# A change to a kernel

A Trainium2 kernel in raw Bass. Each change is traced through the code before it is run; then its result is given, and at the end why.

## The inputs

From the reference program:

~~~python
D_MODEL = 2048
BATCH = 1
SEQ = 512
DEPTH = 1
CHUNK = 64
HEAD_DIM = 64
EPS = 1e-5
A_Q_HEADS = 16
A_KV_HEADS = 4
A_GROUP = A_Q_HEADS // A_KV_HEADS
A_WINDOW = 128
A_PREV_CHUNKS = A_WINDOW // CHUNK - 1
A_WIDTH = A_Q_HEADS * HEAD_DIM
A_KV_WIDTH = A_KV_HEADS * HEAD_DIM
B_HEADS = 16
B_PREV_CHUNKS = 8
B_REL_CLIP = 256
B_WIDTH = B_HEADS * HEAD_DIM
IN_WIDTH = A_WIDTH + 2 * A_KV_WIDTH + 3 * B_WIDTH
D_FF = 4 * D_MODEL
NEG_INF = -1e30
kernel_name = "gated_chunk_hybrid_swa_relbias_encoder"
_drawn_inputs = setup_inputs
def setup_inputs(seed: int = 0) -> dict:
    key = jax.random.key(seed)
    ks = jax.random.split(key, 16)
    f32 = jnp.float32
    def w(k, shape, fan_in):
        return jax.random.normal(k, shape, f32) * (fan_in ** -0.5)
    return {
        "x": jax.random.normal(ks[0], (BATCH, SEQ, D_MODEL), f32),
        "norm_mix_g": 1.0 + 0.05 * jax.random.normal(ks[1], (DEPTH, D_MODEL), f32),
        "w_in": w(ks[2], (DEPTH, D_MODEL, IN_WIDTH), D_MODEL),
        "a_sinks": 0.5 * jax.random.normal(ks[3], (DEPTH, A_KV_HEADS, A_GROUP), f32),
        "b_rel_bias": 0.1 * jax.random.normal(ks[4], (DEPTH, B_HEADS, 2 * B_REL_CLIP + 1), f32),
        "w_branch_a": w(ks[5], (DEPTH, A_WIDTH, D_MODEL), A_WIDTH),
        "w_branch_b": w(ks[6], (DEPTH, B_WIDTH, D_MODEL), B_WIDTH),
        "w_gate": w(ks[7], (DEPTH, D_MODEL, 2 * D_MODEL), D_MODEL),
        "w_out": w(ks[8], (DEPTH, D_MODEL, D_MODEL), D_MODEL),
        "norm_mlp_g": 1.0 + 0.05 * jax.random.normal(ks[9], (DEPTH, D_MODEL), f32),
        "w_mlp_in": w(ks[10], (DEPTH, D_MODEL, D_FF), D_MODEL),
        "w_mlp_out": w(ks[11], (DEPTH, D_FF, D_MODEL), D_FF),
        "norm_final_g": 1.0 + 0.05 * jax.random.normal(ks[12], (D_MODEL,), f32),
    }
def setup_inputs(seed=0):
    import zlib
    import numpy as np
    out = dict(_drawn_inputs(seed))
    spreads = {}
    factors = {'norm_mix_g': 4.055, 'a_sinks': 52.776, 'b_rel_bias': 8.0, 'norm_mlp_g': 2.921}
    for name, (base, spread) in spreads.items():
        noise = np.random.default_rng([zlib.crc32(name.encode()), seed]).standard_normal(out[name].shape)
        drawn = base * np.exp(spread * noise) if base else spread * noise
        out[name] = __import__('jax').numpy.asarray(drawn.astype(out[name].dtype))
    for name, factor in factors.items():
        out[name] = (out[name] * factor).astype(out[name].dtype)
    return out
~~~

## The kernel

This version passes the check below. Parts that the changes do not touch are left out, as marked.

~~~python
from contextlib import ExitStack
import numpy as np
import concourse.bass as bass
from concourse import mybir
F32 = mybir.dt.float32
F32R = mybir.dt.float32r
ALU = mybir.AluOpType
ACT = mybir.ActivationFunctionType
AX = mybir.AxisListType
P = 128
D = 2048
SEQ = 512
CHUNK = 64
DH = 64
A_HEADS, A_KV, B_HEADS = 16, 4, 16
HEADS = A_HEADS + B_HEADS
A_WIDTH, A_KVW, B_WIDTH = A_HEADS * DH, A_KV * DH, B_HEADS * DH
REL = 256
D_FF = 4 * D
EPS = 1e-5
MASKED = -1e30
LOWEST = -3.0e38
KB = D // P
TT = SEQ // P
CB = 256
KU = 4
QC = 512
LAND, SPLIT = 4, 2
FC = D_FF // D
CB_CHUNK = D // CB
STRIP = 512
REL_ROW = 640
BLOCKS = ([("k", "a", 0), ("v", "a", 0), ("q", "a", 0), ("q", "a", 1), ("k", "b", 0), ("q", "a", 2),
# ... lines 34 to 40 left out
SCORES_AT = [13 + 2 * k for k in range(16)] + [46, 48, 51, 53, 56, 59, 62, 65, 68, 71, 74, 76, 78, 81, 83, 85]
TURN_AT = [n + 1 for n in SCORES_AT]
PV_AT = [n + 2 for n in SCORES_AT]
PV_AT[28] = 81
def block_no(kind, mixer, index):
    return BLOCKS.index((kind, mixer, index))
def ready_count(c):
    return sum(kind != "g" for kind, _, _ in BLOCKS[:c + 1])
def slot_of(mixer, g):
    return 1 if mixer == "a" else g % 2
def head_tiles(h):
    out, at = [], 0
    for t in range(TT):
        first = max(0, t - 1) if h < A_HEADS else 0
        n = (t - first + 1) * P
        if h < A_HEADS:
            bank, col = ((4, 0), (4, P), (5, 0), (5, 2 * P))[t]
        else:
            bank, col = ((4, 0), (4, P), (5, 0), (6, 0))[t]
        out.append((first, n, bank, col, at))
        at += n
    return out
def bank_end(h, t):
    tiles = head_tiles(h)
    return max(i for i in range(TT) if tiles[i][2] == tiles[t][2]) + 1
PV_BANK = 7
PROBS = sum(n for _, n, _, _, _ in head_tiles(HEADS - 1))
def build(nc, x, w_in, a_sinks, b_rel_bias, w_branch_a, w_branch_b, w_gate, w_out,
          w_mlp_in, w_mlp_out, norm_final_g, norm_gains, identity_in, alibi_in, out):
    rel_rows = nc.dram_tensor("rel_rows", (B_HEADS, REL_ROW), F32, kind="Internal").ap()
    x_tiles = x[0].rearrange("(t p) d -> p t d", p=P)
    out_tiles = out[0].rearrange("(t p) d -> p t d", p=P)
    def rows(w):
        return w[0].rearrange("(k p) n -> p k n", p=P)
    win, wga, wba, wbb = rows(w_in), rows(w_gate), rows(w_branch_a), rows(w_branch_b)
    wout, wup, wdown = rows(w_out), rows(w_mlp_in), rows(w_mlp_out)
    with ExitStack() as ctx:
        def sb(name, shape, dt=F32, into=ctx):
            return into.enter_context(nc.sbuf_tensor(name, shape, dt))
        def sem(name):
            return ctx.enter_context(nc.semaphore(name))
        bank = ctx.enter_context(nc.psum_tensor("bank", [P, 8, 512], F32))
        landing = sb("landing", [P, LAND, 1024])
        w_hi = sb("w_hi", [P, SPLIT, 1024], F32R)
        w_lo = sb("w_lo", [P, SPLIT, 1024], F32R)
        stream = sb("stream", [P, TT * D])
        xn_hi = sb("xn_hi", [P, KB, SEQ], F32R)
        xn_lo = sb("xn_lo", [P, KB, SEQ], F32R)
        side = sb("side", [P, 4096])
# ... lines 90 to 93 left out
        stat = sb("stat", [P, 6, TT])
# ... lines 95 to 112 left out
        at_hi = sb("at_hi", [P, KB, SEQ], F32R)
        at_lo = sb("at_lo", [P, KB, SEQ], F32R)
        gain_row = sb("gain_row", [P, D])
        x_tok = stream[:].rearrange("p (t d) -> p t d", t=TT)
# ... lines 117 to 125 left out
        def v_part(s, part):
            return v_parts[:, s, :, :, part * DH:(part + 1) * DH].rearrange("p t h d -> p (t h) d")
# ... lines 128 to 147 left out
        squared = sem("squared")
        others_squared = sem("others_squared")
        stat_step = sem("stat_step")
        var_ready = sem("var_ready")
        ones_ready = sem("ones_ready")
        root_ready = sem("root_ready")
        diagonal_ready = sem("diagonal_ready")
        row_made = sem("row_made")
        row_ready = sem("row_ready")
        turned = sem("turned")
        norm_hi = sem("norm_hi")
        norm_lo = sem("norm_lo")
        scaled_ready = sem("scaled_ready")
        unit_landed = [sem(f"unit_landed{s}") for s in range(LAND)]
        unit_hi = sem("unit_hi")
        unit_lo = sem("unit_lo")
        unit_used = sem("unit_used")
# ... lines 165 to 189 left out
        gain3_landed = sem("gain3_landed")
        tile_done = sem("tile_done")
        tile_added = sem("tile_added")
        relu_done = sem("relu_done")
        sq_done = sem("sq_done")
        hidden_hi = sem("hidden_hi")
        hidden_lo = sem("hidden_lo")
        final_ready = sem("final_ready")
        stored = sem("stored")
        B2 = UNITS1 // 4
        LOOP2, PER2 = 3, 6
        B2_END = B2 + LOOP2 * PER2
        B3 = B2_END + 2
        B4 = B3 + 8
        N_BLOCKS1 = len(BLOCKS)
        NBR = D // CB
        SQUARED_X = 4 * 2
        FIRST_PAIRS, PAIRS = (4, 6, 0, 2, 0, 2, 4, 6), (0, 2, 4, 6, 0, 2, 4, 6)
        ROUND = 4 * (TT - 1)
        SPREAD_BANK = 6
        def quad_of(phase3, q):
            return 4 * ((q + 1) % 2) if phase3 else 4 * (q % 2)
        def turned_bank(i, second):
            return quad_of(True, i // 4) + i % 4 if second else 2 + i % 6
        block = ctx.enter_context(nc.Block())
        @block.sync
        def _(sp):
            def load(b, u, src, width):
                s = u % LAND
                if not (isinstance(b, int) and b == 0):
                    sp.wait_ge(unit_lo, 4 * b + (u - LAND + 1))
                dst = landing[:, s, :].rearrange("p (k n) -> p k n", n=width)
                sp.dma_start(dst, src).then_inc(unit_landed[s], 16)
            def load_block(b, w, col, units=4):
                for u in range(units):
                    load(b, u, w[:, KU * u:KU * (u + 1), bass.ds(col, CB)], CB)
            def strip(h):
                if h >= 2:
                    sp.wait_ge(biased, TT * (h - 1))
                if h < A_HEADS:
                    sp.dma_start(strips[:, h % 2, 0:2 * P], alibi_in[h]).then_inc(strip_landed[h % 2], 16)
                else:
                    if h == A_HEADS:
                        sp.wait_ge(rel_stored, 16)
                    row = bass.AP(rel_rows.tensor, (h - A_HEADS) * REL_ROW, [[1, P], [1, STRIP]])
                    sp.dma_start(strips[:, h % 2, :], row).then_inc(strip_landed[h % 2], 16)
            def load_x(g):
                cols = slice(g * QC, (g + 1) * QC)
                sp.dma_start(x_tok[:, :, cols], x_tiles[:, :, cols]).then_inc(x_landed[g], 16)
# ... lines 239 to 259 left out
            def load_branches(b, nb):
                for u in range(2):
                    load(b, u, wba[:, KU * u:KU * (u + 1), bass.ds(nb * CB, CB)], CB)
                for u in range(2):
                    load(b, 2 + u, wbb[:, KU * u:KU * (u + 1), bass.ds(nb * CB, CB)], CB)
# ... lines 265 to 272 left out
            for q in range(4):
                for u in range(8):
                    cols = slice(q * QC, (q + 1) * QC)
                    load(B3 + 2 * q + u // 4, u % 4, wout[:, 2 * u:2 * u + 2, cols], QC)
                    if u == 5:
                        for r in ((0, 1) if q == 0 else (q + 1,) if q < 3 else ()):
                            if r < 2:
                                sp.wait_ge(merged, NBR)
                            else:
                                sp.wait_ge(tile_added, TT * (r - 1))
                            sp.dma_start(x_again[:, r % 2], x_tiles[:, :, r * QC:(r + 1) * QC])\
                                .then_inc(x2_landed[r % 2], 16)
            def load_up(b, col):
                for j in range(CB_CHUNK):
                    load_block(b + j, wup, col + j * CB)
            def load_down(b, k):
                for q in range(4):
                    for u in range(8):
                        load(b + 2 * q + u // 4, u % 4,
                             wdown[:, bass.ds(k + 2 * u, 2), q * QC:(q + 1) * QC], QC)
            load_up(B4, 0)
            sp.dma_start(gain_row[:], norm_final_g.rearrange("(o d) -> o d", o=1).partition_broadcast(P))\
                .then_inc(gain3_landed, 16)
            with sp.Fori(0, FC - 1) as f:
                load_down(f * 16 + (B4 + 8), f * KB)
                load_up(f * 16 + (B4 + 16), f * D + D)
            last = B4 + 16 * (FC - 1) + 8
            load_down(last, KB * (FC - 1))
            for u in range(8):
                load(last + 8 + u // 4, u % 4, wdown[:, KB * (FC - 1) + 2 * u:KB * (FC - 1) + 2 * u + 2, 3 * QC:], QC)
            for t in range(TT):
                for half in range(2):
                    sp.wait_ge(final_ready, 4 * t + 2 * half + 2)
                    cols = slice(half * D // 2, (half + 1) * D // 2)
                    sp.dma_start(out_tiles[:, t, cols], x_tok[:, t, cols]).then_inc(stored, 16)
            sp.wait_ge(stored, 16 * 2 * TT)
        @block.scalar
        def _(act):
            def split(b, u):
                s = u % SPLIT
                act.wait_ge(unit_landed[u % LAND], 16 * b + 16)
                if not (isinstance(b, int) and 4 * b + u < SPLIT):
                    act.wait_ge(unit_used, 4 * b + (u - SPLIT + 1))
                nc.scalar.activation(w_hi[:, s, :], landing[:, u % LAND, :], ACT.Copy).then_inc(unit_hi, 1)
            def norm_block(i, second, x_hi):
                act.wait_ge(turned, KB * second + i + 1)
                nc.scalar.activation(x_hi[:, i, :], bank[:, turned_bank(i, second), :], ACT.Copy,
                                     scale=gains[:, second, i:i + 1]).then_inc(norm_hi, 1)
            def roots(t0, t1, count):
                act.wait_ge(var_ready, count)
                nc.scalar.activation(stat[:, 2, t0:t1], stat[:, 1, t0:t1], ACT.Sqrt).then_inc(root_ready, 1)
            def rms_to_all(count):
                act.wait_ge(row_made, count)
                nc.scalar.activation(rms_row[:], bank[:, SPREAD_BANK, :], ACT.Copy).then_inc(row_ready, 1)
            def evacuate(c):
                kind, mixer, i = BLOCKS[c]
# ... lines 329 to 344 left out
            def exponentials(h):
                act.wait_ge(max_ready, h + 1)
                if h < A_HEADS:
                    nc.scalar.activation(sink_exp[:], neg_max[:], ACT.Exp, bias=sinks[:, h:h + 1])
                for t, (_, n, _, _, at) in enumerate(head_tiles(h)):
                    nc.scalar.activation(probs[:, at:at + n], probs[:, at:at + n], ACT.Exp,
                                         bias=neg_max[:, t:t + 1], accum_out=row_sum[:, t:t + 1])\
                        .then_inc(exp_done, 1)
            def turned_probs(h):
                for t, (first, n, bk, col, _) in enumerate(head_tiles(h)):
                    act.wait_ge(pt_done, TT * h + bank_end(h, t))
                    nc.scalar.activation(pt_hi[:, t, first * P:first * P + n], bank[:, bk, col:col + n], ACT.Copy)\
                        .then_inc(pt_hi_done, 1)
            def attended(h):
                act.wait_ge(pv_done, h + 1)
                o = (h % 2) * DH
                if h >= 2:
                    act.wait_ge(att_ready, h - 1)
                nc.scalar.activation(from_v_lo[o:o + DH, :], bank[DH:P, PV_BANK, :], ACT.Copy)\
                    .then_inc(att_lo, 1)
            def stage(n):
                if n in PV_AT:
                    attended(PV_AT.index(n))
                if n in SCORES_AT:
                    exponentials(SCORES_AT.index(n))
                if n in TURN_AT:
                    turned_probs(TURN_AT.index(n))
                if n % KU == 0:
                    evacuate(n // KU - 1)
# ... lines 374 to 404 left out
            def outputs_hi(groups):
                for g in groups:
                    if g == KB // 2 - 1:
                        act.wait_ge(att_ready, HEADS)
                    nc.scalar.activation(at_hi[:, 2 * g:2 * g + 2, :], feat[:, 2 * g:2 * g + 2, :], ACT.Copy)\
                        .then_inc(at_hi_done, 1)
# ... lines 411 to 415 left out
            def gates(s, m, nb):
                act.wait_ge(scaled_ready, 2 * nb + (m + 1 + N_BLOCKS1 - 4))
                nc.scalar.activation(gate[:, s, m], gate[:, s, m], ACT.Sigmoid).then_inc(gate_ready, 1)
# ... lines 419 to 438 left out
            def merged_part(nb):
                act.wait_ge(merged, nb + 1)
                nc.scalar.activation(xn_hi[:, 2 * nb:2 * nb + 2, :], feat[:, 2 * nb:2 * nb + 2, :], ACT.Copy)\
                    .then_inc(merged_hi, 1)
            merged_part(0)
            split(B2_END, 2)
            merged_part(1)
            split(B2_END, 3)
            merged_part(2)
            for u in range(4):
                split(B2_END + 1, u)
                merged_part(3 + u)
            def sum_squares(q, t):
                unused = at_lo[:, TT * q + t, :]
                nc.scalar.activation(unused, x_tok[:, t, q * QC:(q + 1) * QC], ACT.Square,
                                     accum_out=squares[:, t, q:q + 1]).then_inc(squared, 1)
            def out_quarter(b, first_tile, prev, extra=None):
                for u in range(8):
                    split(b + u // 4, u % 4)
                    if u == 1 and extra is not None:
                        extra()
                    if u == 2 and prev is not None:
                        for t in range(TT):
                            act.wait_ge(tile_added, first_tile + t + 1)
                            sum_squares(prev, t)
                    if u in (5, 6) and prev is not None:
                        for i in (0, 1):
                            norm_block(4 * prev + 2 * (u - 5) + i, 1, at_hi)
            def last_tiles(first_tile, t0, t1, count):
                for t in range(t0, t1):
                    act.wait_ge(tile_added, first_tile + 3 * TT + t + 1)
                    sum_squares(3, t)
                roots(t0, t1, count)
            out_quarter(B3, 0, None, lambda: merged_part(NBR - 1))
            for q in range(1, 4):
                out_quarter(B3 + 2 * q, TT * (q - 1), q - 1)
            split(B4, 0)
            split(B4, 1)
# ... lines 477 to 481 left out
            rms_to_all(2)
            def hidden(j, count):
                act.wait_ge(relu_done, count + 1)
                nc.scalar.activation(xn_hi[:, 2 * j:2 * j + 2, :].rearrange("p b n -> p (b n)"), relu_z, ACT.Square)\
                    .then_inc(hidden_hi, 1)
            def up(b, count, started):
                for j in range(1 if started else 0, CB_CHUNK):
                    for u in range(4):
                        split(b + j, u)
                        if u == 1 and j:
                            hidden(j - 1, count + (j - 1))
            def down(b, count):
                for q in range(4):
                    for u in range(8):
                        split(b + 2 * q + u // 4, u % 4)
                        if q == 0 and u == 1:
                            hidden(CB_CHUNK - 1, count + (CB_CHUNK - 1))
            up(B4, 0, True)
            with act.Fori(0, FC - 1) as f:
                down(f * 16 + (B4 + 8), f * CB_CHUNK)
                up(f * 16 + (B4 + 16), f * CB_CHUNK + CB_CHUNK, False)
            last = B4 + 16 * (FC - 1) + 8
            tiles_before = 4 * TT + 4 * TT * (FC - 1)
            for q in range(5):
                for u in range(8):
                    split(last + 2 * q + u // 4, u % 4)
                    if q == 0 and u == 1:
                        hidden(CB_CHUNK - 1, CB_CHUNK * FC - 1)
                    if 0 < q < 4 and u == 2:
                        for t in range(TT):
                            act.wait_ge(tile_added, tiles_before + TT * (q - 1) + t + 1)
                            sum_squares(q - 1, t)
                    if q == 4 and u == 2:
                        last_tiles(tiles_before, 0, 2, 3)
            last_tiles(tiles_before, 2, 4, 4)
        @block.vector
        def _(dve):
            steps = [0]
            def step(ins):
                steps[0] += 1
                ins.then_inc(stat_step, 1)
                dve.wait_ge(stat_step, steps[0])
            def split(b, u):
                s = u % SPLIT
                dve.wait_ge(unit_hi, 4 * b + (u + 1))
                nc.vector.tensor_tensor(w_lo[:, s, :], landing[:, u % LAND, :], w_hi[:, s, :].bitcast(F32),
                                        ALU.subtract).then_inc(unit_lo, 1)
            def inverse_rms(t0, t1, squares_count, roots_count):
                dve.wait_ge(squared, squares_count)
                total, v, root, r, a, c = (stat[:, k, t0:t1] for k in range(6))
                step(nc.vector.tensor_reduce(total, squares[:, t0:t1, :], AX.X, ALU.add))
                nc.vector.tensor_scalar(v, total, 1.0 / D, EPS, ALU.mult, ALU.add).then_inc(var_ready, 1)
                dve.wait_ge(root_ready, roots_count)
                step(nc.vector.reciprocal(r, root))
                step(nc.vector.tensor_tensor(a, r, r, ALU.mult))
                step(nc.vector.tensor_tensor(c, a, v, ALU.mult))
                step(nc.vector.tensor_scalar(a, c, -0.5, 1.5, ALU.mult, ALU.add))
                step(nc.vector.tensor_tensor(c, r, a, ALU.mult))
                return c
            def to_rows(t_inverse):
                shape = [P, TT, P]
                nc.vector.tensor_tensor(rms_diagonal, identity[:].unsqueeze(1).broadcast_to(shape),
                                        t_inverse.unsqueeze(2).broadcast_to(shape), ALU.mult)\
                    .then_inc(diagonal_ready, 1)
            def norm_block(i, second, x_hi, x_lo):
                dve.wait_ge(norm_hi, KB * second + i + 1)
                nc.vector.scalar_tensor_tensor(out=x_lo[:, i, :], in0=bank[:, turned_bank(i, second), :],
                                               scalar=gains[:, second, i:i + 1], in1=x_hi[:, i, :].bitcast(F32),
                                               op0=ALU.mult, op1=ALU.subtract).then_inc(norm_lo, 1)
            def by_token(blocks):
                return rms_row[:].unsqueeze(1).broadcast_to([P, blocks, SEQ])
            def scale(dst, t, g, inverse, gain, done):
                cols = slice(g * QC, (g + 1) * QC)
                nc.vector.scalar_tensor_tensor(out=dst[:, cols], in0=x_tok[:, t, cols], scalar=inverse,
                                               in1=gain[:, cols], op0=ALU.mult, op1=ALU.mult).then_inc(done, 1)
            def scale_block(c):
                kind, mixer, i = BLOCKS[c]
                dve.wait_ge(unit_used, KU * (c + 1))
                if c == 0:
                    dve.wait_ge(row_ready, 1)
                    dve.wait_ge(rel_stored, 16)
                pair = bank[:, 2 * (c % 2):2 * (c % 2) + 2, :]
                if ready_count(c - 1) and (kind != "g" or i == 1):
                    dve.wait_ge(proj_ready, ready_count(c - 1))
                if kind == "g":
                    ins = nc.vector.tensor_tensor(gate[:, i, "ab".index(mixer)], pair, by_token(2), ALU.mult)
                elif kind == "k":
                    ins = nc.vector.tensor_tensor(scaled[:, 0:2, :], pair, by_token(2), ALU.mult)
                elif kind == "v":
                    ins = nc.vector.tensor_tensor(
                        scaled[:, 0:2, :].rearrange("p b (t n) -> p (b t) n", t=2),
                        pair.rearrange("p b (t n) -> p (b t) n", t=2),
                        stat[:, 5, :].unsqueeze(2).broadcast_to([P, TT, CB]), ALU.mult)
                elif mixer == "b":
                    ins = nc.vector.scalar_tensor_tensor(out=scaled[:, 0:2, :], in0=pair, scalar=DH ** -0.5,
                                                         in1=by_token(2), op0=ALU.mult, op1=ALU.mult)
                else:
                    r = (i % 2) * DH
                    for hh in range(4):
                        src = bank[(hh % 2) * DH:(hh % 2 + 1) * DH, 2 * (c % 2) + hh // 2, :]
                        ins = nc.vector.scalar_tensor_tensor(
                            out=scaled[r:r + DH, hh, :], in0=src, scalar=DH ** -0.5,
                            in1=rms_row[r:r + DH, :], op0=ALU.mult, op1=ALU.mult)
                ins.then_inc(scaled_ready, 1)
            def block_lo(c):
                if BLOCKS[c][0] == "g":
                    return
                dve.wait_ge(proj_hi, ready_count(c))
                src, hi, lo = block_parts(c)
                nc.vector.tensor_tensor(lo, src, hi.bitcast(F32), ALU.subtract).then_inc(proj_ready, 1)
# ... lines 592 to 612 left out
            def attended(h):
                dve.wait_ge(att_lo, h + 1)
                o = (h % 2) * DH
                nc.vector.tensor_tensor(feat[o:o + DH, h // 2, :], bank[0:DH, PV_BANK, :],
                                        from_v_lo[o:o + DH, :], ALU.add).then_inc(att_ready, 1)
# ... lines 618 to 630 left out
            def turned_probs(h):
                for t, (first, n, bk, col, _) in enumerate(head_tiles(h)):
                    dve.wait_ge(pt_hi_done, TT * h + bank_end(h, t))
                    nc.vector.tensor_tensor(pt_lo[:, t, first * P:first * P + n], bank[:, bk, col:col + n],
                                            pt_hi[:, t, first * P:first * P + n].bitcast(F32), ALU.subtract)\
                        .then_inc(pt_lo_done, 1)
# ... lines 637 to 694 left out
            def scaled_a(b, s, nb):
                dve.wait_ge(unit_used, 4 * b + 2)
                dve.wait_ge(gate_ready, 2 * nb + 2)
                nc.vector.tensor_tensor(feat[:, bass.ds(2 * nb, 2), :], gate[:, s, 0], bank[:, 0:2, :], ALU.mult)\
                    .then_inc(branch_a, 1)
            def merge_b(b, s, nb):
                dve.wait_ge(unit_used, 4 * b + 4)
                nc.vector.tensor_tensor(gate[:, s, 1], gate[:, s, 1], bank[:, 2:4, :], ALU.mult)\
                    .then_inc(branch_b, 1)
                dve.wait_ge(branch_a, nb + 1)
                dve.wait_ge(branch_b, nb + 1)
                nc.vector.tensor_tensor(feat[:, bass.ds(2 * nb, 2), :], feat[:, bass.ds(2 * nb, 2), :],
                                        gate[:, s, 1], ALU.add).then_inc(merged, 1)
            def gate_logits(b, s, m, nb):
                dve.wait_ge(unit_used, 4 * b + 4)
                dve.wait_ge(merged, nb - 1)
                nc.vector.tensor_tensor(gate[:, s, m], bank[:, 2 * m:2 * m + 2, :], by_token(2), ALU.mult)\
                    .then_inc(scaled_ready, 1)
# ... lines 713 to 736 left out
            def merged_part(nb):
                dve.wait_ge(merged_hi, nb + 1)
                nc.vector.tensor_tensor(xn_lo[:, 2 * nb:2 * nb + 2, :], feat[:, 2 * nb:2 * nb + 2, :],
                                        xn_hi[:, 2 * nb:2 * nb + 2, :].bitcast(F32), ALU.subtract)\
                    .then_inc(merged_lo, 1)
# ... lines 742 to 754 left out
            def tile_complete(k, tiles, before, b):
                if k < tiles - 1:
                    dve.wait_ge(tile_done, before + (k + 1))
                else:
                    dve.wait_ge(unit_used, 4 * b + 8)
            def residual(q, t, before, b):
                tile_complete(t, TT, before, b)
                add_tile(q, t)
            def add_tile(q, t):
                dst = x_tok[:, t, q * QC:(q + 1) * QC]
                nc.vector.tensor_tensor(dst, dst, bank[:, quad_of(False, q) + t, :], ALU.add)\
                    .then_inc(tile_added, 1)
            def residual3(q):
                dve.wait_ge(x2_landed[q % 2], 16 * (q // 2 + 1))
                for t in range(TT):
                    tile_complete(t, TT, (TT - 1) * q, B3 + 2 * q)
                    nc.vector.tensor_tensor(x_tok[:, t, q * QC:(q + 1) * QC], x_again[:, q % 2, t, :],
                                            bank[:, quad_of(True, q) + t, :], ALU.add).then_inc(tile_added, 1)
# ... lines 773 to 793 left out
            def hidden(b, j, pair, count):
                dve.wait_ge(unit_used, 4 * b + 4)
                if j == 0:
                    dve.wait_ge(row_ready, 2)
                relu_pair, square_pair = (buf.rearrange("p (b n) -> p b n", b=2) for buf in (relu_z, relu_sq))
                nc.vector.scalar_tensor_tensor(out=relu_pair, in0=bank[:, pair:pair + 2, :], scalar=0.0,
                                               in1=by_token(2), op0=ALU.max, op1=ALU.mult).then_inc(relu_done, 1)
                dve.wait_ge(relu_done, count + 1)
                nc.vector.tensor_tensor(square_pair, relu_pair, relu_pair, ALU.mult).then_inc(sq_done, 1)
                dve.wait_ge(sq_done, count + 1)
                dve.wait_ge(hidden_hi, count + 1)
                nc.vector.tensor_tensor(xn_lo[:, 2 * j:2 * j + 2, :], square_pair,
                                        xn_hi[:, 2 * j:2 * j + 2, :].bitcast(F32), ALU.subtract)\
                    .then_inc(hidden_lo, 1)
            def up(b, count, started, before):
                for j in range(1 if started else 0, CB_CHUNK):
                    for u in range(4):
                        split(b + j, u)
                        if u == 1 and j:
                            hidden(b + j - 1, j - 1, (FIRST_PAIRS if started else PAIRS)[j - 1], count + (j - 1))
                        if u == 1 and not j and before is not None:
                            for t in range(TT):
                                residual(3, t, before + 3 * (TT - 1), b - 2)
            def down(b, count, before):
                for q in range(4):
                    for u in range(8):
                        split(b + 2 * q + u // 4, u % 4)
                        if q == 0 and u == 1:
                            hidden(b - 1, CB_CHUNK - 1, 6, count + (CB_CHUNK - 1))
                        if q > 0 and u == 1:
                            for t in range(TT):
                                residual(q - 1, t, before + (TT - 1) * (q - 1), b + 2 * (q - 1))
            up(B4, 0, True, None)
            with dve.Fori(0, FC - 1) as f:
                down(f * 16 + (B4 + 8), f * CB_CHUNK, f * ROUND + ROUND)
                up(f * 16 + (B4 + 16), f * CB_CHUNK + CB_CHUNK, False, f * ROUND + ROUND)
            last = B4 + 16 * (FC - 1) + 8
            before = ROUND * FC
            down(last, CB_CHUNK * (FC - 1), before)
            def finish(t, gs, c):
                for g in gs:
                    scale(x_tok[:, t, :], t, g, c, gain_row, final_ready)
            for u in range(8):
                split(last + 8 + u // 4, u % 4)
                if u == 1:
                    for t in (0, 1):
                        tile_complete(t, 2, before + 3 * (TT - 1), last + 6)
                        add_tile(3, t)
                if u == 2:
                    c = inverse_rms(0, 2, SQUARED_X + 16 + 14, 3)
                    dve.wait_ge(gain3_landed, 16)
                if u in (3, 4, 5, 6):
                    finish((u - 3) // 2, (0, 1) if u % 2 else (2, 3), c[:, (u - 3) // 2:(u - 3) // 2 + 1])
            for t in (2, 3):
                tile_complete(t - 2, 2, before + 3 * (TT - 1) + 1, last + 8)
                add_tile(3, t)
            c = inverse_rms(2, 4, SQUARED_X + 16 + 16, 4)
            for t in (2, 3):
                finish(t, range(4), c[:, t - 2:t - 1])
        @block.tensor
        def _(pe):
            def product(dst, a_hi, a_lo, b_hi, b_lo, start, stop, **kw):
                nc.tensor.matmul(dst, a_hi, b_hi, start=start, stop=False, **kw)
                nc.tensor.matmul(dst, a_hi, b_lo, start=False, stop=False, **kw)
                return nc.tensor.matmul(dst, a_lo, b_hi, start=False, stop=stop, **kw)
            def turn(i, second):
                for t in range(TT):
                    ins = nc.tensor.transpose(bank[:, turned_bank(i, second), t * P:(t + 1) * P],
                                              x_tok[:, t, i * P:(i + 1) * P], identity[:])
                ins.then_inc(turned, 1)
            def spread_rms(second):
                pe.wait_ge(ones_ready, second + 1)
                pe.wait_ge(diagonal_ready, second + 1)
                nc.tensor.matmul(bank[:, SPREAD_BANK, :], ones, rms_diagonal.rearrange("p t n -> p (t n)"),
                                 start=True, stop=True).then_inc(row_made, 1)
            def turn_x(i):
                if i == 0:
                    pe.wait_ge(x_start_landed, 16)
                elif i % 4 == 0 or i == 2:
                    pe.wait_ge(x_landed[i // 4], 16)
                if i >= 6:
                    pe.wait_ge(norm_lo, i - 5)
                turn(i, 0)
# ... lines 877 to 892 left out
            def features(b, u, pair, k0, first, last, x_hi, x_lo):
                pe.wait_ge(unit_lo, 4 * b + (u + 1))
                s = u % SPLIT
                wh = w_hi[:, s, :].rearrange("p (k n) -> p k n", n=CB)
                wl = w_lo[:, s, :].rearrange("p (k n) -> p k n", n=CB)
                for nb in range(2):
                    for k in range(KU):
                        cols = slice(nb * P, (nb + 1) * P)
                        ins = product(bank[:, pair + nb, :], wh[:, k, cols], wl[:, k, cols],
                                      x_hi[:, k0 + k, :], x_lo[:, k0 + k, :],
                                      first and k == 0, last and k == KU - 1)
                ins.then_inc(unit_used, 1)
# ... lines 905 to 934 left out
            def turn_probs(h):
                for t, (_, n, bk, col, at) in enumerate(head_tiles(h)):
                    pe.wait_ge(probs_ready, TT * h + t + 1)
                    for k in range(n // P):
                        ins = nc.tensor.transpose(bank[:, bk, col + k * P:col + (k + 1) * P],
                                                  probs[:, at + k * P:at + (k + 1) * P], identity[:])
                    ins.then_inc(pt_done, 1)
# ... lines 942 to 978 left out
            def branches(b, nb):
                pe.wait_ge(scaled_ready, 2 * nb + (N_BLOCKS1 - 1))
                for u in range(2):
                    pe.wait_ge(at_lo_done, 2 * u + 2)
                    features(b, u, 0, KU * u, u == 0, u == 1, at_hi, at_lo)
                pe.wait_ge(scaled_ready, 2 * nb + N_BLOCKS1)
                for u in range(2):
                    pe.wait_ge(at_lo_done, 2 * u + 6)
                    features(b, 2 + u, 2, KB // 2 + KU * u, u == 0, u == 1, at_hi, at_lo)
            def gate_block(b, pair, left):
                pe.wait_ge(branch_b if pair else branch_a, left)
                for u in range(4):
                    features(b, u, 2 * pair, KU * u, u == 0, u == 3, xn_hi, xn_lo)
# ... lines 992 to 999 left out
            pe.wait_ge(branch_a, NBR - 1)
            for u in range(2):
                features(B2_END + 1, u, 0, KU * u, u == 0, u == 1, at_hi, at_lo)
            pe.wait_ge(branch_b, NBR - 1)
            for u in range(2):
                features(B2_END + 1, 2 + u, 2, KB // 2 + KU * u, u == 0, u == 1, at_hi, at_lo)
            def quarter(b, first_bank, before, x_hi, x_lo, ready=None, tiles=range(TT), after=None):
                for u in range(8):
                    pe.wait_ge(unit_lo, 4 * b + (u + 1))
                    s = u % SPLIT
                    wh = w_hi[:, s, :].rearrange("p (k n) -> p k n", n=QC)
                    wl = w_lo[:, s, :].rearrange("p (k n) -> p k n", n=QC)
                    if ready is not None:
                        ready(u)
                    for k in range(2):
                        kb = 2 * u + k
                        for t in tiles:
                            if kb == 0:
                                before(t)
                            cols = slice(t * P, (t + 1) * P)
                            ins = product(bank[:, first_bank + t, :], x_hi[:, kb, cols], x_lo[:, kb, cols],
                                          wh[:, k, :], wl[:, k, :], kb == 0, kb == KB - 1)
                            if kb == KB - 1 and t != tiles[-1]:
                                ins.then_inc(tile_done, 1)
                    ins.then_inc(unit_used, 1)
                    if after is not None:
                        after(u)
            def before3(q):
                def wait(t):
                    if q == 0 and t == 0:
                        pe.wait_ge(att_ready, HEADS)
                    if q == 1 and t == 0:
                        pe.wait_ge(branch_b, NBR)
                    if q >= 2:
                        pe.wait_ge(norm_lo, KB + 4 * (q - 2) + t + 1)
                return wait
            def turn_quarter(q):
                pe.wait_ge(tile_added, TT * (q + 1))
                for i in range(4 * q, 4 * q + 4):
                    turn(i, 1)
# ... lines 1040 to 1053 left out
            def up(b, count, tiles):
                for j in range(0 if tiles is not None else 1, CB_CHUNK):
                    if tiles is None and j >= 4:
                        pe.wait_ge(relu_done, (3, 4, 1, 2)[j - 4])
                    elif j >= 4:
                        pe.wait_ge(relu_done, count + (j - 3))
                    elif tiles is not None:
                        pe.wait_ge(tile_added, tiles + 2 * TT + 2 * j + 2)
                    elif j == 1:
                        pe.wait_ge(row_ready, 2)
                    for u in range(4):
                        features(b + j, u, (PAIRS if tiles is not None else FIRST_PAIRS)[j], KU * u, u == 0, u == 3, at_hi, at_lo)
            def down(b, count, tiles, quarters=range(4)):
                for q in quarters:
                    def before(t, q=q):
                        if q < 2 and t % 2 == 0:
                            pe.wait_ge(relu_done, count + (5 + 2 * q + t // 2))
                        if q >= 2:
                            pe.wait_ge(tile_added, tiles + (TT * (q - 2) + t + 1))
                    def ready(u):
                        pe.wait_ge(hidden_lo, count + (u + 1))
                    quarter(b + 2 * q, quad_of(False, q), before, xn_hi, xn_lo, ready if q == 0 else None)
            up(B4, 0, None)
            with pe.Fori(0, FC - 1) as f:
                tiles = f * (4 * TT) + 4 * TT
                down(f * 16 + (B4 + 8), f * CB_CHUNK, tiles)
                up(f * 16 + (B4 + 16), f * CB_CHUNK + CB_CHUNK, tiles)
            last = B4 + 16 * (FC - 1) + 8
            down(last, CB_CHUNK * (FC - 1), 4 * TT * FC, range(3))
            def before_last(t):
                pe.wait_ge(tile_added, 4 * TT * FC + TT + t + 1)
            quarter(last + 6, quad_of(False, 3), before_last, xn_hi, xn_lo, None, (0, 1))
            quarter(last + 8, quad_of(False, 3), before_last, xn_hi, xn_lo, None, (2, 3))
def last_scores_before_q(mixer, i):
    if mixer == "a":
        return 4 * (i - 1) if i >= 2 else 0
    return A_HEADS if i == 0 else A_HEADS if i == 1 else A_HEADS + 4 * (i - 1)
_INS = ["x", "w_in", "a_sinks", "b_rel_bias", "w_branch_a", "w_branch_b", "w_gate",
        "w_out", "w_mlp_in", "w_mlp_out", "norm_final_g"]
def alibi_strips():
    slopes = (2.0 ** (-8.0 * np.arange(1, A_HEADS + 1) / A_HEADS)).astype(np.float32)
    r, v = np.arange(P)[:, None], np.arange(2 * P)[None, :]
    dist = np.abs(r + v - (P - 1)).astype(np.float32)
    key_chunk = (2 * P - 1 - v) // CHUNK
    query_chunk = 2 + r // CHUNK
    seen = (key_chunk <= query_chunk) & (key_chunk >= query_chunk - 1)
    return np.where(seen[None], -slopes[:, None, None] * dist[None], np.float32(MASKED)).astype(np.float32)
def kernel(**inputs):
# ... lines 1102 to 1108 left out
    for name in [*_INS, *others]:
        a = np.ascontiguousarray(others[name] if name in others else inputs[name])
        arrays[f"in_{name}"] = a
        args.append(nc.dram_tensor(f"in_{name}", a.shape, _mybir.dt.from_np(a.dtype), kind="ExternalInput").ap())
    args.append(nc.dram_tensor("out_0", (1, SEQ, D), F32, kind="ExternalOutput").ap())
# ... lines 1114 to 1117 left out
~~~

## The check

Each version is built for the chip and then run in the instruction-level simulator with its race detector on. The run must end, and the outputs must be finite and agree with the reference within bounds. A version can fail by a data race, a semaphore race, a deadlock, NaN or inf, wrong values, a read of memory that it has not written, or a refusal by the build. The simulator fills memory that was never written with NaN and refuses most reads of bytes that still belong to an earlier tile. The race detector takes semaphore waits and drains, with what follows from them, as order. Queue order serves between TensorE's matmuls and transposes, except in the row-tile case below; on another engine it does not order a compute instruction's write after an earlier compute instruction's read, whatever the distance. It also counts as data races, when nothing orders them, two engines on one PSUM bank and 32-partition quadrant, reads included; two matmuls from different row tiles of one tiling mode into one bank and quadrant; and two Pool instructions in which different Q7 cores both read or both write the same 16 partitions, the cores being counted from each operand's start partition. A wait on an engine's compute instruction covers its earlier compute instructions. Most reads of SBUF or PSUM bytes last written under another tensor's name are refused, padding included.

## Change 1, to the kernel above

~~~diff
--- before.py
+++ after.py
@@ -151,6 +151,8 @@
         var_ready = sem("var_ready")
         ones_ready = sem("ones_ready")
         root_ready = sem("root_ready")
+        inverse_ready = sem("inverse_ready")
+        gained = sem("gained")
         diagonal_ready = sem("diagonal_ready")
         row_made = sem("row_made")
         row_ready = sem("row_ready")
@@ -194,7 +196,8 @@
         sq_done = sem("sq_done")
         hidden_hi = sem("hidden_hi")
         hidden_lo = sem("hidden_lo")
-        final_ready = sem("final_ready")
+        left_ready = sem("left_ready")
+        right_ready = sem("right_ready")
         stored = sem("stored")
         B2 = UNITS1 // 4
         LOOP2, PER2 = 3, 6
@@ -205,8 +208,13 @@
         NBR = D // CB
         SQUARED_X = 4 * 2
         FIRST_PAIRS, PAIRS = (4, 6, 0, 2, 0, 2, 4, 6), (0, 2, 4, 6, 0, 2, 4, 6)
+        LAST_GROUPS = ((0, 2), (2, 3), (3, 4))
         ROUND = 4 * (TT - 1)
         SPREAD_BANK = 6
+        def split_slot(u, kept):
+            if kept is not None:
+                return (buf[:, 2 * kept:2 * kept + 2, :].rearrange("p k n -> p (k n)") for buf in (at_hi, at_lo))
+            return w_hi[:, u % SPLIT, :], w_lo[:, u % SPLIT, :]
         def quad_of(phase3, q):
             return 4 * ((q + 1) % 2) if phase3 else 4 * (q % 2)
         def turned_bank(i, second):
@@ -298,22 +306,20 @@
                 load_up(f * 16 + (B4 + 16), f * D + D)
             last = B4 + 16 * (FC - 1) + 8
             load_down(last, KB * (FC - 1))
-            for u in range(8):
-                load(last + 8 + u // 4, u % 4, wdown[:, KB * (FC - 1) + 2 * u:KB * (FC - 1) + 2 * u + 2, 3 * QC:], QC)
             for t in range(TT):
-                for half in range(2):
-                    sp.wait_ge(final_ready, 4 * t + 2 * half + 2)
+                for half, ready in enumerate((left_ready, right_ready)):
+                    sp.wait_ge(ready, t + 1)
                     cols = slice(half * D // 2, (half + 1) * D // 2)
                     sp.dma_start(out_tiles[:, t, cols], x_tok[:, t, cols]).then_inc(stored, 16)
             sp.wait_ge(stored, 16 * 2 * TT)
         @block.scalar
         def _(act):
-            def split(b, u):
-                s = u % SPLIT
+            def split(b, u, kept=None):
                 act.wait_ge(unit_landed[u % LAND], 16 * b + 16)
                 if not (isinstance(b, int) and 4 * b + u < SPLIT):
                     act.wait_ge(unit_used, 4 * b + (u - SPLIT + 1))
-                nc.scalar.activation(w_hi[:, s, :], landing[:, u % LAND, :], ACT.Copy).then_inc(unit_hi, 1)
+                hi, _ = split_slot(u, kept)
+                nc.scalar.activation(hi, landing[:, u % LAND, :], ACT.Copy).then_inc(unit_hi, 1)
             def norm_block(i, second, x_hi):
                 act.wait_ge(turned, KB * second + i + 1)
                 nc.scalar.activation(x_hi[:, i, :], bank[:, turned_bank(i, second), :], ACT.Copy,
@@ -448,8 +454,12 @@
             for u in range(4):
                 split(B2_END + 1, u)
                 merged_part(3 + u)
-            def sum_squares(q, t):
+            def sum_squares(q, t, final=False):
                 unused = at_lo[:, TT * q + t, :]
+                if final:
+                    unused = side[:, 2048 + t * QC:2048 + (t + 1) * QC]
+                    if q:
+                        act.wait_ge(squared, SQUARED_X + 16 + TT * (q - 1) + t + 1)
                 nc.scalar.activation(unused, x_tok[:, t, q * QC:(q + 1) * QC], ACT.Square,
                                      accum_out=squares[:, t, q:q + 1]).then_inc(squared, 1)
             def out_quarter(b, first_tile, prev, extra=None):
@@ -464,10 +474,10 @@
                     if u in (5, 6) and prev is not None:
                         for i in (0, 1):
                             norm_block(4 * prev + 2 * (u - 5) + i, 1, at_hi)
-            def last_tiles(first_tile, t0, t1, count):
+            def last_tiles(first_tile, t0, t1, count, final=False):
                 for t in range(t0, t1):
                     act.wait_ge(tile_added, first_tile + 3 * TT + t + 1)
-                    sum_squares(3, t)
+                    sum_squares(3, t, final)
                 roots(t0, t1, count)
             out_quarter(B3, 0, None, lambda: merged_part(NBR - 1))
             for q in range(1, 4):
@@ -502,18 +512,22 @@
                 up(f * 16 + (B4 + 16), f * CB_CHUNK + CB_CHUNK, False)
             last = B4 + 16 * (FC - 1) + 8
             tiles_before = 4 * TT + 4 * TT * (FC - 1)
-            for q in range(5):
+            for q in range(4):
                 for u in range(8):
-                    split(last + 2 * q + u // 4, u % 4)
+                    split(last + 2 * q + u // 4, u % 4, u if q == 3 else None)
                     if q == 0 and u == 1:
                         hidden(CB_CHUNK - 1, CB_CHUNK * FC - 1)
-                    if 0 < q < 4 and u == 2:
+                    if q > 0 and u == 2:
                         for t in range(TT):
                             act.wait_ge(tile_added, tiles_before + TT * (q - 1) + t + 1)
-                            sum_squares(q - 1, t)
-                    if q == 4 and u == 2:
-                        last_tiles(tiles_before, 0, 2, 3)
-            last_tiles(tiles_before, 2, 4, 4)
+                            sum_squares(q - 1, t, True)
+            for group, (t0, t1) in enumerate(LAST_GROUPS):
+                last_tiles(tiles_before, t0, t1, 3 + group, True)
+                act.wait_ge(inverse_ready, 3 + group)
+                act.wait_ge(gained, 3)
+                for t in range(t0, t1):
+                    left = x_tok[:, t, 0:D // 2]
+                    nc.scalar.activation(left, left, ACT.Copy, scale=stat[:, 5, t:t + 1]).then_inc(left_ready, 1)
         @block.vector
         def _(dve):
             steps = [0]
@@ -521,10 +535,10 @@
                 steps[0] += 1
                 ins.then_inc(stat_step, 1)
                 dve.wait_ge(stat_step, steps[0])
-            def split(b, u):
-                s = u % SPLIT
+            def split(b, u, kept=None):
                 dve.wait_ge(unit_hi, 4 * b + (u + 1))
-                nc.vector.tensor_tensor(w_lo[:, s, :], landing[:, u % LAND, :], w_hi[:, s, :].bitcast(F32),
+                hi, lo = split_slot(u, kept)
+                nc.vector.tensor_tensor(lo, landing[:, u % LAND, :], hi.bitcast(F32),
                                         ALU.subtract).then_inc(unit_lo, 1)
             def inverse_rms(t0, t1, squares_count, roots_count):
                 dve.wait_ge(squared, squares_count)
@@ -536,7 +550,8 @@
                 step(nc.vector.tensor_tensor(a, r, r, ALU.mult))
                 step(nc.vector.tensor_tensor(c, a, v, ALU.mult))
                 step(nc.vector.tensor_scalar(a, c, -0.5, 1.5, ALU.mult, ALU.add))
-                step(nc.vector.tensor_tensor(c, r, a, ALU.mult))
+                nc.vector.tensor_tensor(c, r, a, ALU.mult).then_inc(inverse_ready, 1)
+                dve.wait_ge(inverse_ready, roots_count)
                 return c
             def to_rows(t_inverse):
                 shape = [P, TT, P]
@@ -550,10 +565,6 @@
                                                op0=ALU.mult, op1=ALU.subtract).then_inc(norm_lo, 1)
             def by_token(blocks):
                 return rms_row[:].unsqueeze(1).broadcast_to([P, blocks, SEQ])
-            def scale(dst, t, g, inverse, gain, done):
-                cols = slice(g * QC, (g + 1) * QC)
-                nc.vector.scalar_tensor_tensor(out=dst[:, cols], in0=x_tok[:, t, cols], scalar=inverse,
-                                               in1=gain[:, cols], op0=ALU.mult, op1=ALU.mult).then_inc(done, 1)
             def scale_block(c):
                 kind, mixer, i = BLOCKS[c]
                 dve.wait_ge(unit_used, KU * (c + 1))
@@ -814,10 +825,17 @@
                         if u == 1 and not j and before is not None:
                             for t in range(TT):
                                 residual(3, t, before + 3 * (TT - 1), b - 2)
-            def down(b, count, before):
+            def times_gain(q):
+                dve.wait_ge(squared, SQUARED_X + 16 + TT * (q + 1))
+                h = x_tok[:, :, q * QC:(q + 1) * QC]
+                gain = gain_row[:, q * QC:(q + 1) * QC].unsqueeze(1).broadcast_to([P, TT, QC])
+                nc.vector.tensor_tensor(h, h, gain, ALU.mult).then_inc(gained, 1)
+            def down(b, count, before, final=False):
                 for q in range(4):
                     for u in range(8):
-                        split(b + 2 * q + u // 4, u % 4)
+                        split(b + 2 * q + u // 4, u % 4, u if final and q == 3 else None)
+                        if final and q > 0 and u == 4:
+                            times_gain(q - 1)
                         if q == 0 and u == 1:
                             hidden(b - 1, CB_CHUNK - 1, 6, count + (CB_CHUNK - 1))
                         if q > 0 and u == 1:
@@ -829,27 +847,24 @@
                 up(f * 16 + (B4 + 16), f * CB_CHUNK + CB_CHUNK, False, f * ROUND + ROUND)
             last = B4 + 16 * (FC - 1) + 8
             before = ROUND * FC
-            down(last, CB_CHUNK * (FC - 1), before)
-            def finish(t, gs, c):
-                for g in gs:
-                    scale(x_tok[:, t, :], t, g, c, gain_row, final_ready)
-            for u in range(8):
-                split(last + 8 + u // 4, u % 4)
-                if u == 1:
-                    for t in (0, 1):
-                        tile_complete(t, 2, before + 3 * (TT - 1), last + 6)
-                        add_tile(3, t)
-                if u == 2:
-                    c = inverse_rms(0, 2, SQUARED_X + 16 + 14, 3)
-                    dve.wait_ge(gain3_landed, 16)
-                if u in (3, 4, 5, 6):
-                    finish((u - 3) // 2, (0, 1) if u % 2 else (2, 3), c[:, (u - 3) // 2:(u - 3) // 2 + 1])
-            for t in (2, 3):
-                tile_complete(t - 2, 2, before + 3 * (TT - 1) + 1, last + 8)
-                add_tile(3, t)
-            c = inverse_rms(2, 4, SQUARED_X + 16 + 16, 4)
-            for t in (2, 3):
-                finish(t, range(4), c[:, t - 2:t - 1])
+            dve.wait_ge(gain3_landed, 16)
+            down(last, CB_CHUNK * (FC - 1), before, True)
+            for group, (t0, t1) in enumerate(LAST_GROUPS):
+                for t in range(t0, t1):
+                    if group == 0 and t == t1 - 1:
+                        dve.wait_ge(unit_used, 4 * (last + 8))
+                    else:
+                        dve.wait_ge(tile_done, before + 3 * (TT - 1) + (t + 1 if group == 0 else group + 1))
+                    add_tile(3, t)
+                inverse_rms(t0, t1, SQUARED_X + 16 + 12 + t1, 3 + group)
+                for t in range(t0, t1):
+                    c = stat[:, 5, t:t + 1]
+                    if t == 0:
+                        dve.wait_ge(gained, 3)
+                    nc.vector.tensor_scalar(x_tok[:, t, D // 2:3 * QC], x_tok[:, t, D // 2:3 * QC], c, None, ALU.mult)
+                    nc.vector.scalar_tensor_tensor(out=x_tok[:, t, 3 * QC:], in0=x_tok[:, t, 3 * QC:], scalar=c,
+                                                   in1=gain_row[:, 3 * QC:], op0=ALU.mult, op1=ALU.mult)\
+                        .then_inc(right_ready, 1)
         @block.tensor
         def _(pe):
             def product(dst, a_hi, a_lo, b_hi, b_lo, start, stop, **kw):
@@ -1003,12 +1018,10 @@
             pe.wait_ge(branch_b, NBR - 1)
             for u in range(2):
                 features(B2_END + 1, 2 + u, 2, KB // 2 + KU * u, u == 0, u == 1, at_hi, at_lo)
-            def quarter(b, first_bank, before, x_hi, x_lo, ready=None, tiles=range(TT), after=None):
+            def quarter(b, first_bank, before, x_hi, x_lo, ready=None, tiles=range(TT), after=None, kept=False):
                 for u in range(8):
                     pe.wait_ge(unit_lo, 4 * b + (u + 1))
-                    s = u % SPLIT
-                    wh = w_hi[:, s, :].rearrange("p (k n) -> p k n", n=QC)
-                    wl = w_lo[:, s, :].rearrange("p (k n) -> p k n", n=QC)
+                    wh, wl = (part.rearrange("p (k n) -> p k n", n=QC) for part in split_slot(u, u if kept else None))
                     if ready is not None:
                         ready(u)
                     for k in range(2):
@@ -1082,8 +1095,14 @@
             down(last, CB_CHUNK * (FC - 1), 4 * TT * FC, range(3))
             def before_last(t):
                 pe.wait_ge(tile_added, 4 * TT * FC + TT + t + 1)
-            quarter(last + 6, quad_of(False, 3), before_last, xn_hi, xn_lo, None, (0, 1))
-            quarter(last + 8, quad_of(False, 3), before_last, xn_hi, xn_lo, None, (2, 3))
+            quarter(last + 6, quad_of(False, 3), before_last, xn_hi, xn_lo, None, (0, 1), kept=True)
+            for t in (2, 3):
+                before_last(t)
+                for kb in range(KB):
+                    ins = product(bank[:, quad_of(False, 3) + t, :], xn_hi[:, kb, t * P:(t + 1) * P],
+                                  xn_lo[:, kb, t * P:(t + 1) * P], at_hi[:, kb, :], at_lo[:, kb, :],
+                                  kb == 0, kb == KB - 1)
+                ins.then_inc(tile_done, 1)
 def last_scores_before_q(mixer, i):
     if mixer == "a":
         return 4 * (i - 1) if i >= 2 else 0
~~~

### Trace

1. Hunks in order:
   - Semaphores `inverse_ready`, `gained`, `left_ready` and `right_ready` are added, and `final_ready` goes.
   - `LAST_GROUPS` and `split_slot` are added; a kept unit u lives in `at_hi`/`at_lo` rows 2u, 2u+1.
   - SP drops the last 8 reloads and waits on two per-half semaphores.
   - ACT `split` gains `kept`. `sum_squares` with `final` writes `side[:, 2048+t*512:...]`. The final loop has 4 quarters, then three groups that scale the left half.
   - DVE `split` gains `kept`, `inverse_rms` ends on `inverse_ready`, and `scale` is removed. `times_gain` and a new tail are added.
   - PE `quarter` gains `kept`; tiles 2 and 3 use the kept weights.

2. Constants: KB=16, TT=4, FC=4, ROUND=12, `last = B4+56`. `before` = 48 for `tile_done`, and `tiles_before` = 16+48 = 64 = `4*TT*FC`.

3. Is the unit accounting still closed? SP loads 32 units, blocks `last`..`last+7`. ACT and DVE split 4×8 each. PE runs `range(3)` plus `quarter(last+6)`, also 32. The final `unit_used` is `4*(last+8)`, exactly the DVE wait for tile 1. No remaining wait names block `last+8` as a unit. Counts agree.

4. Kept storage: is `at_hi` still being read when q=3 writes it? At u=0 ACT waits `unit_used` ≥ 4*(last+6)-1, far beyond the last `up`, which read `at_hi`/`at_lo`. A PE wait covers earlier PE instructions. DVE's `at_lo` write follows `unit_hi`, which follows that ACT wait. Rows 0-1, 6-7 and 14-15 for u=0, 3, 7 are disjoint.

5. Shapes: two rows of 512 flatten to 1024, matching `landing[:, u % LAND, :]`. The two-item generator unpacks into `hi, lo`. `quarter` regards it as k=2, n=512, so row kb=2u+k is what the later loop reads as `at_hi[:, kb, :]`. The tensors are F32R like `w_hi`, and `.bitcast(F32)` is applied to a contiguous view. PE reads each unit after `unit_lo`; the loop for tiles 2 and 3 follows all eight such waits. Every byte is written under the same tensor name first.

6. Could ACT's square scratch destroy the kept `at_lo`? The final calls all pass True: `sum_squares(q - 1, t, True)` and `last_tiles(..., True)`. They go to `side`, columns 2048 to 4095 at most, inside its 4096. The views of `side` are in lines left out. The first final square waits `tile_added` ≥ 65, after DVE's last `hidden`, which itself waited `hidden_hi`; thus reads of `relu_z` by ACT, of `relu_sq` by DVE, and residual reads from phase 3 are ordered before it. No printed line reads such scratch later. Whether some other live view lies there cannot be seen.

7. Scratch write after write: `squared` is 8+16 = 24 before the final pass. Quarter 0 raises it to 28. For q=1, t=0 the wait is 25, the q=0, t=0 write to the same columns. For q=3, t=3 it is 24+8+4 = 36, the q=2, t=3 write. Each reuse has its own wait.

8. `times_gain(q)`: DVE runs it at quarters 1, 2, 3, u=4. It waits `squared` ≥ 28, 32, 36. ACT reaches those after its u=2 sums, which wait `tile_added` from DVE's residuals at u=1. DVE's split of u=4 is already behind ACT's u=4 split, so no cycle forms. The squares therefore read the ungained stream, and the addition's write is ordered through ACT. `gain_row` is waited by `gain3_landed` before `down`. The operands are SBUF, starting at partition 0, shape [128,4,512] with a stride-0 middle dim on the gain.

9. PSUM at the end: `quad_of(False, 3)` = 4, banks 4..7. `before_last(t)` waits 64+4+t+1 = 69..72, the q=1 residual of the same bank. Tile 0 signals `tile_done` = 48+9+1 = 58, and DVE waits 58. Tile 1 uses `unit_used`. Tile 2 gives 59 = 57+(1+1), tile 3 gives 60 = 57+(2+1). While PE writes bank 5, DVE reads 4; while PE writes 6 or 7, DVE reads lower banks. The Trainium skill's PSUM page makes the hazard one of bank and quadrant, and no bank is shared here. Each accumulation begins with `kb == 0` and its own bank, so `first_mm` clears no other group.

10. The inverse: `inverse_rms(0,2,38,3)`, `(2,3,39,4)`, `(3,4,40,5)`. Squares counts are 36+t1, correct. ACT `roots` waits `var_ready` 3, 4, 5 and raises `root_ready` alike. `inverse_ready` counts one per call, so equality with `roots_count` needs the two earlier calls to pass 1 and 2. Those calls are left out, but the old tail used 3 for its third call, and each ACT `roots` gives one increment. Within the chain, `step` still separates earlier writes and reads; the last write is now fenced by `inverse_ready`, as the Trainium skill's VectorE page requires for a pointer scalar read by the next instruction. Stat columns of the groups are disjoint.

11. ACT's left half: `left` is columns 0:1024, squared earlier on ACT and rewritten by `times_gain(0)` and `(1)`. ACT waits `gained` 3 before reading. Its scale `stat[:, 5, t:t+1]` is waited through 3+group. A Copy with a pointer scale is the form `norm_block` uses. The scale is an SBUF operand at partition 0, legal.

12. DVE's right half: columns 1024:1536 wait `gained` 3 at t=0, covering later t. Columns 1536:2048 were added by DVE and squared by ACT; the `squared` wait orders both. The `tensor_scalar` has no increment, yet the next instruction's `right_ready` covers it. Is the gain applied once? Quarters 0..2 in `times_gain`, quarter 3 in the fused op: yes.

13. Storing: `left_ready` and `right_ready` each rise in t order 1..4, and SP waits t+1 for each half. DMA reads start after complete writes. `stored` ends at 16*8 = 128, matching.

14. Cycle search in the tail: DVE adds tiles 0 and 1, ACT sums and roots, DVE inverts, both scale. Group 1 needs only PE tile 2, which waited older residuals. ACT finishes group 0 without needing group 1. No cycle. The removed `scale` has no printed caller other than the removed `finish`; left-out lines could hold one, though normalisation there uses `norm_block`. SBUF does not grow, and semaphores grow by three net.

15. The riskiest access is the overwrite of `at_hi`/`at_lo` as kept weights, closed by the `unit_used` wait in ACT `split` and `unit_hi` in DVE `split`. In-place `times_gain` is closed by `dve.wait_ge(squared, ...)`. No fault was found in printed lines; remaining risk sits in unseen views of `side` and earlier calls. The forecast is a pass.

Verdict before the run: it passes the check (chance of passing: 88 in 100).

### Result

The version passed the check.

## Why change 1 passed

A near version deadlocked:

~~~text
DeadlockException: Deadlock detected!
simulate(): machine quiescent with 53 timeline(s) still parked — deadlock:
  core 0 I-1284: parked on SemWait { wait: SyncWait { sync_type: semaphore, id: 166, ant_name: Some("left_ready"), wait_mode: sem_ge_imm, wait_value: Some(1), wait_reg: None }, receive_overhead_ns: 0 }
  core 0 I-14925: parked on SemWait { wait: SyncWait { sync_type: semaphore, id: 130, ant_name: Some("unit_lo"), wait_mode: sem_ge_imm, wait_value: Some(453), wait_reg: None }, receive_overhead_ns: 29 }
~~~

From that version to this one:

~~~diff
--- before.py
+++ after.py
@@ -213,6 +213,6 @@
         SPREAD_BANK = 6
         def split_slot(u, kept):
-            if kept:
-                return (buf[:, 2 * u:2 * u + 2, :].rearrange("p k n -> p (k n)") for buf in (at_hi, at_lo))
+            if kept is not None:
+                return (buf[:, 2 * kept:2 * kept + 2, :].rearrange("p k n -> p (k n)") for buf in (at_hi, at_lo))
             return w_hi[:, u % SPLIT, :], w_lo[:, u % SPLIT, :]
         def quad_of(phase3, q):
@@ -315,5 +315,5 @@
         @block.scalar
         def _(act):
-            def split(b, u, kept=False):
+            def split(b, u, kept=None):
                 act.wait_ge(unit_landed[u % LAND], 16 * b + 16)
                 if not (isinstance(b, int) and 4 * b + u < SPLIT):
@@ -515,5 +515,5 @@
             for q in range(4):
                 for u in range(8):
-                    split(last + 2 * q + u // 4, u if q == 3 else u % 4, q == 3)
+                    split(last + 2 * q + u // 4, u % 4, u if q == 3 else None)
                     if q == 0 and u == 1:
                         hidden(CB_CHUNK - 1, CB_CHUNK * FC - 1)
@@ -536,5 +536,5 @@
                 ins.then_inc(stat_step, 1)
                 dve.wait_ge(stat_step, steps[0])
-            def split(b, u, kept=False):
+            def split(b, u, kept=None):
                 dve.wait_ge(unit_hi, 4 * b + (u + 1))
                 hi, lo = split_slot(u, kept)
@@ -834,6 +834,5 @@
                 for q in range(4):
                     for u in range(8):
-                        kept = final and q == 3
-                        split(b + 2 * q + u // 4, u if kept else u % 4, kept)
+                        split(b + 2 * q + u // 4, u % 4, u if final and q == 3 else None)
                         if final and q > 0 and u == 4:
                             times_gain(q - 1)
@@ -1023,5 +1022,5 @@
                 for u in range(8):
                     pe.wait_ge(unit_lo, 4 * b + (u + 1))
-                    wh, wl = (part.rearrange("p (k n) -> p k n", n=QC) for part in split_slot(u, kept))
+                    wh, wl = (part.rearrange("p (k n) -> p k n", n=QC) for part in split_slot(u, u if kept else None))
                     if ready is not None:
                         ready(u)
~~~

The easiest place to break is the unit count behind the waits once u runs to 7. The block argument is already `last + 2 * q + u // 4`, so u must enter the waits modulo 4. This version passes `u % 4` for counting and a separate `kept` for the slot. For q=3, u=4, ACT then waits `unit_used` for 4*(last+7)-1 = 4*last+27, and PE can use 4*last+28 units without this split. DVE waits `unit_hi` for 4*last+29, the count that this very split raises.

The near version passed `u if q == 3 else u % 4`, so u=4 was counted twice. ACT waited for 4*last+31 against at most 4*last+28, and DVE for `unit_hi` 4*last+33. PE in turn waited `unit_lo` 4*(last+6)+5.

The message shows I-14925 at `unit_lo` 453. With last=106, which follows if `UNITS1` is 88 (its line is left out), that is 424+29, unit u=4. I-1284, waiting for `left_ready` 1, is the store at the end of that chain. The message prints no wait of ACT or DVE; by the counts above the cycle is ACT on PE's `unit_used`, PE on DVE's `unit_lo`, and DVE on ACT's `unit_hi`.

The deciding rule is in the code: a wait above what its producer can reach first never clears.

The trace in hindsight. The forecast was right. Step 3 decided the unit totals: 4×8 = 32, ending at `4*(last+8)`. Step 4 tried the `unit_used` wait only at u=0, so the per-trip wait at u=4, where the near version stopped, was not worked. Steps 6, 10 and 14 rested on left-out lines: other views of `side`, the earlier `inverse_rms` calls, other callers of `scale`. The pass settles those for the simulator; a chip was not run.

To carry over. When a split helper gains a second use of its unit index, recompute each semaphore wait at the first index past the block size (here u=4): where the block argument already advances with `u // 4`, the index that counts and the index that picks the slot must stay separate.
